# A change to a kernel

A Trainium2 kernel in raw Bass. Each change is traced through the code before it is run; then its result is given, and at the end why.

## The inputs

From the reference program:

~~~python
D_MODEL = 1024
BATCH = 1
SEQ = 1024
DEPTH = 2
GRID_W = 64
EPS = 1e-6
A_HEADS = 8
A_HEAD_DIM = D_MODEL // 16
A_WIDTH = A_HEADS * A_HEAD_DIM
CONV_WIDTH = 3
B_GROUPS = 4
B_GROUP_DIM = D_MODEL // 8
B_WIDTH = B_GROUPS * B_GROUP_DIM
EVEN_IN = 4 * A_WIDTH + 2 * B_WIDTH
EVEN_MIX = A_WIDTH + B_WIDTH
HEAD_DIM = 128
N_HEADS = D_MODEL // HEAD_DIM
N_KV_HEADS = N_HEADS // 4
Q_WIDTH = N_HEADS * HEAD_DIM
KV_WIDTH = N_KV_HEADS * HEAD_DIM
ODD_IN = 2 * Q_WIDTH + 2 * KV_WIDTH
ROPE_THETA = 10000.0
Q_BLOCK = 128
N_EVEN = (DEPTH + 1) // 2
N_ODD = DEPTH // 2
DEPTH_2 = 1
D_MIX = 2 * D_MODEL
D_POOL = D_MIX // 2
D_MLSTM = D_MIX - D_POOL
POOL_WINDOWS = (2, 4, 8, 16)
N_POOL_GROUPS = len(POOL_WINDOWS)
POOL_GROUP_DIM = D_POOL // N_POOL_GROUPS
N_HEADS_2 = 4
HEAD_DIM_2 = D_MLSTM // N_HEADS_2
QKV_BLOCK = 4
N_QKV_BLOCKS = D_MLSTM // QKV_BLOCK
CONV_WIDTH_2 = 5
CHUNK = 128
N_DIRS = 2
NEG_INF = -1e30
_drawn_inputs = setup_inputs
def setup_inputs(seed=0):
    out = dict(first_inputs(seed))
    for name, value in second_inputs(seed + 1).items():
        if name != "x":
            out[name + "_2"] = value
    return out
def setup_inputs(seed=0):
    import zlib
    import numpy as np
    out = dict(_drawn_inputs(seed))
    spreads = {}
    factors = {'norm_odd': 8.0, 'q_gain': 8.0, 'k_gain': 8.0, 'conv_b_2': 4.996}
    for name, (base, spread) in spreads.items():
        noise = np.random.default_rng([zlib.crc32(name.encode()), seed]).standard_normal(out[name].shape)
        drawn = base * np.exp(spread * noise) if base else spread * noise
        out[name] = __import__('jax').numpy.asarray(drawn.astype(out[name].dtype))
    for name, factor in factors.items():
        out[name] = (out[name] * factor).astype(out[name].dtype)
    return out
~~~

## The kernel

This version passes the check below. Parts that the changes do not touch are left out, as marked.

~~~python
from contextlib import ExitStack
import numpy as np
import concourse.bass as bass
from concourse import mybir
P = 128
S = 1024
D = 1024
KT = D // P
HALF = 512
EPS = 1e-6
F32 = mybir.dt.float32
F32R = mybir.dt.float32r
# ... lines 13 to 15 left out
AB = 4
# ... lines 17 to 23 left out
PAD = 8
MH = 4
MD = 256
VE = MD + 1
CH = S // P
NDIR = 2
TAPS2 = 5
NEG = -1e30
# ... lines 32 to 38 stand in the diff
AFTER_P1 = {"P1": -1, "P5": 1, "P6": 2, "P2": 3, "P7": 4, "P3": 5}
SUM_OF = {"P5": 0, "P6": 1, "P7": 2, "P3": 3}
def place(q, name):
    if name == "P4":
        return 7 * q + (7 if q < PAIRS - 1 else 6)
    return max(7 * q + AFTER_P1[name], 0)
def own_blocks(q, name):
    if name == "P4":
        return 3 * q + (4 if q < PAIRS - 1 else 3)
    if q == 0:
        return 1 if name == "P1" else 2
    return 3 * q + (0 if name == "P1" else 2)
def casts(u):
# ... lines 52 to 61 stand in the diff
Y3_UNITS = [(e, i) for i in range(2) for e in range(3)] + [(e, i) for e in range(3, KT) for i in range(2)]
HI_SLOT = (0, 1, 4, 5, 6, 7, 2, 3) + tuple(range(KT, 2 * KT))
PARAMS = {}
_at = 0
for _name, _n in (("norm_even", 8), ("conv_w", 12), ("norm_odd", 8), ("final_norm", 8), ("norm_in", 8),
                  ("norm_out", 8), ("q_gain", 2), ("k_gain", 2), ("pool_scale", 8), ("conv_w2", 40),
                  ("conv_b2", 8), ("mh_norm", 8), ("skip", 8)):
    PARAMS[_name] = _at
    _at += _n
N_PARAMS = _at
def linker(eng, step):
    count = {}
    def link(instruction, semaphore=None):
        semaphore = step if semaphore is None else semaphore
        instruction.then_inc(semaphore, 1)
        count[id(semaphore)] = count.get(id(semaphore), 0) + 1
        eng.wait_ge(semaphore, count[id(semaphore)])
    def signal(semaphore):
        eng.sem_inc(semaphore, 1)
        count[id(semaphore)] = count.get(id(semaphore), 0) + 1
    return link, signal
def build(nc, x_t, weight_units, channel_params, ident_in, dft_d, dft_s, rope, edge, block_mask,
          qkv_blocks, gate_w, gate_b, pool_w, reset_mask, out):
    ctx = ExitStack()
    with ctx:
        def sem(name):
            return ctx.enter_context(nc.semaphore(name))
# ... lines 89 to 101 left out
        at = [-(-nc.sbuf_base // 32) * 32]
# ... lines 103 to 126 left out
        op_hi = keep("op_hi", [P, KT, S], F32R)
# ... lines 128 to 143 left out
        at[0] = tail_start
        spec = keep("spec", [P, RADIX, 2 * P])
        sz_b = keep("sz_b", [P, S])
# ... lines 147 to 149 left out
        at[0] = phase_start
        cmb_hi = keep("cmb_hi", [P, 2, QUAD, HALF], F32R)
        cmb_raw = nc.alloc_sbuf_tensor_at("cmb_raw", [P, 2, QUAD, HALF], F32, offset=at[0])
        cmb_lo = keep("cmb_lo", [P, 2, QUAD, HALF], F32R)
        y_a = keep("y_a", [P, 2, S])
# ... lines 155 to 159 left out
        cv = ax_sb
# ... lines 161 to 165 left out
        second_row = (ax_sb[:, :], sz_b[:, :], y_a[:, 1, :])
        y1_in = [bu_row, parts_row, spec_rows[:, 0:S], spec_rows[:, S:2 * S], flat(tab_s[:, 0, :, :]), flat(tab_s[:, 1, :, :]),
                 y_a[:, 0, :], y_a[:, 1, :]]
        left, right = slice(0, HALF), slice(HALF, S)
        operands = {"P1": (op_hi[:, 0:QUAD, left], op_lo[:, 0:QUAD, left]), "P2": (op_hi[:, QUAD:KT, left], op_lo[:, QUAD:KT, left]),
                    "P3": (op_hi[:, QUAD:KT, right], op_lo[:, QUAD:KT, right]), "P5": (cmb_hi[:, 0], cmb_lo[:, 0]),
                    "P6": (xa_cmb[:, 0:QUAD, left], xa_cmb[:, 0:QUAD, right]), "P7": (cmb_hi[:, 1], cmb_lo[:, 1]),
                    "P4": (xa_cmb[:, QUAD:KT, right], xa_cmb[:, QUAD:KT, left])}
        at[0] = op_start
# ... lines 175 to 184 left out
        at[0] = rest_start
# ... lines 186 to 195 left out
        at[0] = rest_start
# ... lines 197 to 206 left out
        at[0] = op_start + 4 * S * (2 * KT - 4)
# ... lines 208 to 212 left out
        at[0] = phase_start
# ... lines 214 to 234 left out
        at[0] = op_start
# ... lines 236 to 242 left out
        at[0] = op_start + 4 * S * (2 * KT - 2)
# ... lines 244 to 247 left out
        at[0] = phase_start + 4 * KT * (2 * S + 4)
# ... lines 249 to 264 left out
        at[0] = phase_start + 4 * KT * (2 * S + 4)
        b_row = keep("b_row", [36, S])
        a_row = keep("a_row", [36, S])
        at[0] = y_d_start + 4 * 2 * S
# ... lines 269 to 274 left out
        at[0] = rows_start
        g_rows = keep("g_rows", [32, S])
        at[0] = rows_start
# ... lines 278 to 282 left out
        at[0] = op_start
# ... lines 284 to 291 left out
        pair = [ctx.enter_context(nc.psum_tensor(f"pair{i}", [P, S], F32)) for i in range(2)]
# ... lines 293 to 297 left out
        w_hi_done = sem("w_hi_done")
# ... lines 299 to 302 left out
        block_made, product_done, sum_made, sum_low = sem("block_made"), sem("product_done"), sem("sum_made"), sem("sum_low")
        copied, c22_added = sem("copied"), sem("c22_added")
# ... lines 305 to 319 left out
        bu_ready, parts_ready, fft1_done = sem("bu_ready"), sem("parts_ready"), sem("fft1_done")
        spec_ready, fft2_done = sem("spec_ready"), sem("fft2_done")
        ax_ready, silu_b, silu_a = sem("ax_ready"), sem("silu_b"), sem("silu_a")
        scaled_b, scaled_a = sem("scaled_b"), sem("scaled_a")
# ... lines 324 to 362 left out
        def wait_job(eng, job):
            eng.wait_ge(unit_done, plain(last_unit(job) + 1))
# ... lines 365 to 374 left out
        OP0 = {"even": 0, "y1": KT, "odd": 2 * KT, "y2": 3 * KT, "in": 4 * KT, "y3": 5 * KT}
        UNIT0 = {"even": BASE[0], "y1": BASE[1], "odd": BASE[2], "y2": BASE[3], "in": BASE[4], "y3": BASE[5]}
        Y0 = {"y1": 0, "y2": KT, "y3": 2 * KT}
        Y_DRAM = {"y1": y1_dram, "y2": y2_dram, "y3": y3_dram}
        THROUGH = {"y1": KT - 2, "y2": KT - 1, "y3": 2 * KT - 2}
        STORED = {"y1": (0, 0), "y2": (3, 3), "y3": (7, 6)}
        def stored(layer, n):
            return 16 * (STORED[layer][n % 2] + n // 2 + 1)
        def back(layer, k):
            before = {"y1": 0, "y2": int(k < THROUGH["y1"]),
                      "y3": int(k % KT < THROUGH["y1"]) + int(k % KT < THROUGH["y2"])}[layer]
# ... lines 386 to 388 left out
        def side_bank(h, n):
            if h >= 1:
                return pair[1][:, 0:HALF]
            return (pair[1][:, 0:HALF], pair[1][:, HALF:S], aux[:, 0:HALF], aux[:, HALF:S],
                    pair[0][:, 0:HALF], pair[0][:, HALF:S])[n]
        def bank(job):
            return (job + (job >= BASE[5])) % 2
        def space(job):
            return aux[:, 0:S] if job == BASE[5] + 2 else pair[bank(job)][:, :]
        def accumulator(q, name):
            if name == "P2":
                return pair[0][:, 0:HALF]
            if name in ("P5", "P3"):
# ... lines 402 to 408 stand in the diff
        DEEP = QT * (HEADS - 1)
        def square_parts(h):
            return q_hi[:, h % 2, HALF:S], q_lo[:, h % 2, HALF:S]
        def weights_of(m):
            return (pt_b_hi, pt_b_lo) if m > DEFERRED and m % 2 == 0 else (pt_hi, pt_lo)
        PREP = 6
        FIRST_PREP = (0, 1, 2, 4, 5, 3)
        def prep_bank(h, n):
            if h >= 1 or n in (0, 2):
                return aux[:, 0:S]
            return pair[0][:, :] if n == 5 else aux[:, S:2 * S]
# ... lines 420 to 445 left out
        def _(sp):
            loaded = [0]
            def weights_to(n):
                for u in range(loaded[0], min(n, UNITS)):
                    if FAST <= u - RAW < BASE[1]:
                        sp.wait_ge(block_made, own_blocks((u - RAW - FAST) // 2, "P4"))
                    elif u >= RAW:
# ... lines 453 to 455 left out
            def store_y(layer, n, buf):
                if n < THROUGH[layer]:
                    sp.wait_ge(y_made, Y0[layer] + n + 1)
                    sp.dma_start(Y_DRAM[layer][n], buf[:, n % 2, :]).then_inc(y_stored[n % 2], 16)
            def load_y(layer, k, buf, slots):
                sp.wait_ge(y_stored[k % 2], stored(layer, k))
                if k >= slots:
                    sp.wait_ge(op_ready, OP0[layer] + k - slots + 1)
# ... lines 464 to 479 left out
            def load_y1(k):
                sp.wait_ge(y_stored[k % 2], stored("y1", k))
                sp.dma_start(y1_in[k], y1_dram[k]).then_inc(y_in[k], 16)
            for j in range(AB - 1):
                weights_to(6 * j + 10)
                store_y("y1", 2 * j, y_a)
                store_y("y1", 2 * j + 1, y_a)
            weights_to(BASE[1])
            sp.wait_ge(parts_ready, AB)
            load_y1(0)
            sp.wait_ge(fft1_done, AB)
            load_y1(1)
            weights_to(BASE[1] + 2)
            sp.wait_ge(fft2_done, AB)
            for k in range(2, THROUGH["y1"]):
                load_y1(k)
            weights_to(BASE[1] + 4)
            sp.wait_ge(product_done, place(PAIRS - 1, "P6") + 1)
            for k in range(QUAD):
                sp.dma_start(xa[:, k, :], x_t[k]).then_inc(x_loaded[k], 16)
            sp.wait_ge(product_done, place(PAIRS - 1, "P4") + 1)
            for k in range(QUAD, KT):
# ... lines 502 to 508 left out
            for h in range(HEADS):
                weights_to(min(BASE[2] + 12 + 2 * h, BASE[3] + 4))
                store_y("y2", h, y_b)
                if h == HEADS - 2:
                    sp.wait_ge(unit_done, plain(BASE[3]))
                    for k in range(THROUGH["y2"]):
# ... lines 515 to 521 left out
            sp.wait_ge(op_ready, OP0["y2"] + KT)
# ... lines 523 to 638 left out
            for k in range(KT + 4, THROUGH["y3"]):
                load_y("y3", k, xf, KT)
            weights_to(BASE[5] + 6)
            for k in range(KT):
                if k < 6:
                    sp.wait_ge(op_ready, OP0["y3"] + KT + k + 1)
                elif k == 6:
# ... lines 646 to 657 left out
        def _(pool):
            def split(u):
                pool.wait_ge(w_loaded[u % RAW], 16 * (u // RAW + 1))
                if u in (BASE[1], BASE[1] + 1):
                    pool.wait_ge(product_done, place(PAIRS - 1, ("P7", "P4")[u % 2]) + 1)
                elif u >= 2:
# ... lines 664 to 691 left out
            def block(q, name):
                at, u = place(q, name), FAST + 2 * q
# ... lines 694 to 696 left out
                    pool.wait_ge(sum_made, 4 * q + SUM_OF[name] + 1)
                    src = w_sum[:, SUM_OF[name] % 3, :]
                elif name == "P4":
                    pool.wait_ge(w_loaded[(u + 1) % RAW], 16 * ((u + 1) // RAW + 1))
                    src = w_raw[:, (u + 1) % RAW, HALF:S]
                else:
                    pool.wait_ge(w_loaded[u % RAW], 16 * (u // RAW + 1))
                    src = w_raw[:, u % RAW, 0:HALF] if name == "P1" else w_raw[:, u % RAW, HALF:S]
# ... lines 705 to 711 stand in the diff
                    pool.tensor_tensor(lo, src, hi, ALU.subtract).then_inc(block_made, 1)
            for u in range(2, FAST):
                split(u)
            block(0, "P1")
            for q in range(PAIRS):
                if q >= 1:
                    block(q, "P1")
                    block(q - 1, "P4")
                block(q, "P5")
                block(q, "P6")
                block(q, "P2")
                block(q, "P7")
                block(q, "P3")
            block(PAIRS - 1, "P4")
# ... lines 726 to 730 left out
            def scaled(h, n, d):
# ... lines 732 to 738 left out
                elif h >= 1:
# ... lines 740 to 756 left out
        def _(pe):
            def unit(u, job, hi, lo, layer, kt0=0, wait_operand=False, first=True, last=True, slots=None, read=None, between=None,
# ... lines 759 to 765 left out
                for k in range(KT):
                    if wait_operand:
                        pe.wait_ge(op_ready, OP0[layer] + kt0 + k + 1)
# ... lines 769 to 771 left out
                    elif read is not None:
# ... lines 773 to 789 left out
            def high_products(u, k, hi, slot, acc=None, first=True):
                acc = pair[bank(u)] if acc is None else acc
# ... lines 792 to 796 left out
            def low_products(u, k, lo, last, acc=None, kt0=0):
                acc = pair[bank(u)] if acc is None else acc
# ... lines 799 to 803 left out
            def first_pair(u, layer, hi, lo, slots=tuple(range(KT)), last=True, free=None, between=None, begun=0,
# ... lines 805 to 807 left out
                for k in range(begun, KT):
                    pe.wait_ge(hi_ready, OP0[layer] + k + 1)
# ... lines 810 to 812 left out
                if free is not None:
                    free()
                for k in range(ahead):
                    high_products(u + 1, k, hi, slots[k])
                for k in range(KT):
                    pe.wait_ge(op_ready, OP0[layer] + k + 1)
# ... lines 819 to 840 left out
            def half_products(u, job, half, hi, lo, kt0, first, last, between=None):
                cols = slice(half * HALF, (half + 1) * HALF)
                for k in range(KT):
# ... lines 844 to 846 left out
                    for n, (w, x) in enumerate(((wh, hi[:, slot, cols]), (wh, lo[:, kt0 + k, cols]),
                                                (wl, hi[:, slot, cols]))):
                        mm = pe.matmul(pair[bank(job)][:, cols], w, x, start=(first and k == 0 and n == 0),
# ... lines 850 to 873 left out
            for half in range(2):
# ... lines 875 to 879 left out
                for n, (w, x) in enumerate(((w_hi, op_hi), (w_hi, op_lo), (w_lo, op_hi))):
                    pe.matmul(pair[0][:, cols], w[:, 0, 0:P], x[:, 0, cols], start=(n == 0), stop=False)
            for k in range(1, KT + LAG):
                if k < KT:
# ... lines 884 to 886 left out
                    mm = unit_tile(0, 0, op_hi, op_lo, k)
                    if k == KT - 1:
                        mm.then_inc(unit_done, 1)
                if k >= LAG:
# ... lines 891 to 894 left out
                    mm = unit_tile(1, 1, op_hi, op_lo, k - LAG)
            mm.then_inc(unit_done, 1)
            norm_stats(0, acc_a, aux[:, 0:S])
            def fft_channels(j):
                pe.wait_ge(parts_ready, j + 1)
                if j == 0:
                    pe.wait_ge(tables_in, 48)
                    pe.wait_ge(rstd_ready, 1)
                else:
                    pe.wait_ge(y_made, 2 * j - 1)
                for k1 in range(HALF_SET):
                    o = aux[:, k1 * 2 * P:(k1 + 1) * 2 * P]
                    if k1 % 4 == 0:
                        mm = pe.matmul(o, parts[:, k1 // 4, :], tab_d[:, 0, :], start=True, stop=True)
                    else:
                        pe.matmul(o, parts[:, 2 * k1, :], tab_d[:, 0, :], start=True, stop=False)
                        mm = pe.matmul(o, parts[:, 2 * k1 + 1, :], tab_d[:, 1, :], start=False, stop=True)
                mm.then_inc(fft1_done, 1)
            def fft_time(j):
                pe.wait_ge(spec_ready, j + 1)
                for k1 in range(RADIX):
                    o = aux[:, k1 * P:(k1 + 1) * P]
                    pe.matmul(o, spec[:, k1, 0:P], tab_s[:, 0, k1, :], start=True, stop=False)
                    mm = pe.matmul(o, spec[:, k1, P:2 * P], tab_s[:, 1, k1, :], start=False, stop=True)
                mm.then_inc(fft2_done, 1)
            def product(q, name):
# ... lines 921 to 923 left out
                first = name in ("P1", "P2", "P5")
# ... lines 925 to 928 left out
                if name == "P1":
                    pe.wait_ge(pair_free[1], FAST // 2 + max(q - 1, 0))
                elif name in ("P5", "P2"):
                    pe.wait_ge(pair_free[0], FAST // 2 + q)
                elif name == "P6":
                    pe.wait_ge(copied, copy_at(q, "P1"))
                elif name == "P7":
                    pe.wait_ge(copied, copy_at(q, "P6"))
                elif name == "P3":
                    pe.wait_ge(copied, copy_at(q, "P5"))
                else:
                    pe.wait_ge(c22_added, q + 1)
                if q == 0 and name in ("P5", "P6", "P7", "P4"):
                    pe.wait_ge(cmb_low, ("P5", "P6", "P7", "P4").index(name) + 1)
                for k in range(QUAD):
                    cols = slice(col0 + k * P, col0 + (k + 1) * P)
                    for n, (w, x) in enumerate(((w_hi, hi), (w_hi, lo), (w_lo, hi))):
                        mm = pe.matmul(accumulator(q, name), w[:, half, cols], x[:, k, :],
                                       start=(first and k == 0 and n == 0),
                                       stop=(k == QUAD - 1 and n == 2), skip_group_check=(not first))
# ... lines 949 to 963 stand in the diff
                if turn_of == 1:
# ... lines 965 to 972 stand in the diff
                unit(BASE[1] + e, BASE[1] + e, op_hi, op_lo, "y1")
            def v_transpose(g):
                pe.wait_ge(vt_ready, g + 1)
                if g >= 1:
                    pe.wait_ge(v_ready, g)
                for t in range(QT):
                    mm = pe.transpose(aux[:, 2 * HALF + t * P:2 * HALF + (t + 1) * P],
# ... lines 980 to 995 left out
            def piece(h, which, c, quarters):
# ... lines 997 to 999 left out
                if quarters[0] == 0:
# ... lines 1001 to 1003 left out
                    elif h >= 1:
# ... lines 1005 to 1046 left out
            def turn(t):
# ... lines 1048 to 1052 left out
                for k in range(QT):
                    mm = pe.transpose(pair[0][:, k * P:(k + 1) * P],
                                      prob[:, t % 2, k * P:(k + 1) * P], ident[:, :])
                mm.then_inc(t_done, 1)
            def weigh_half(m, half):
# ... lines 1058 to 1063 left out
                for k in range(half * QT // 2, (half + 1) * QT // 2):
                    for n, (v, p) in enumerate(((v_hi, p_hi), (v_hi, p_lo), (v_lo, p_hi))):
                        mm = pe.matmul(pair[1][:, HALF:HALF + 2 * P], v[:, g, k, :], p[:, k, :],
# ... lines 1067 to 1081 left out
            def beside(t):
# ... lines 1083 to 1100 left out
                elif i >= 4:
                    piece(h + 1, 1, (i - 4) // 2, (3,) if i % 2 else (0, 1, 2))
            for t in range(QT * HEADS):
# ... lines 1104 to 1111 left out
                elif t + 3 < QT * HEADS:
# ... lines 1113 to 1119 left out
                if h == HEADS - 1 and i >= QT - 3:
# ... lines 1121 to 1123 left out
                    for k in {QT - 3: (0, 1), QT - 2: (2,), QT - 1: (3, 4)}[i]:
                        pe.wait_ge(hi_ready, OP0["y2"] + k + 1)
# ... lines 1126 to 1134 left out
            first_pair(BASE[3], "y2", opb_hi, opb_lo, free=values_read, begun=5, acc=aux[:, 0:S])
# ... lines 1136 to 1175 left out
            for t in range(KT):
                unit(BASE[4] + t, BASE[4] + t, op_hi, op_lo, "in", wait_operand=(t == 0))
# ... lines 1178 to 1204 left out
            for g in range(4):
                def within(i):
                    if g == 0 and i == 2:
                        gate_halves()
                    elif i >= 2:
                        mix(g, i - 2)
                for i in range(4):
                    unit(BASE[4] + 8 + 4 * g + i, BASE[4] + 8 + 4 * g + i, op_hi, op_lo, "in",
# ... lines 1213 to 1220 left out
            for t in range(KT):
                unit(BASE[4] + 24 + t, BASE[4] + 24 + t, op_hi, op_lo, "in")
# ... lines 1223 to 1236 left out
            def prepare(h, n):
                if h == 0:
                    order = FIRST_PREP.index(n)
                    if order in (2, 3, 5):
                        pe.wait_ge(prep_act, (1, 2, 0, 4)[order - 2])
                    if order == 4:
# ... lines 1243 to 1286 left out
            def inside(h, m):
# ... lines 1288 to 1296 left out
                mm = pe.matmul(pair[0][:, d * HALF:d * HALF + VE], kw_t[:, h % 2, d, c * P:(c + 1) * P],
# ... lines 1298 to 1301 left out
            for h in range(MH):
                for m in range(NDIR * CH):
# ... lines 1304 to 1306 left out
                    if n >= 1:
                        pe.wait_ge(state_ready, NDIR * ((CH - 1) * h + n - 1) + d + 1)
                        pe.wait_ge(cq_ready, NDIR * ((CH - 1) * h + n - 1) + d + 1)
                        for i in range(2):
                            mm = pe.matmul(pair[0][:, d * HALF:d * HALF + VE], cq[:, n % 2, d, i, :],
# ... lines 1312 to 1315 left out
                    elif h + 1 < MH:
# ... lines 1317 to 1350 left out
            first_pair(BASE[5], "y3", o_hi, o_lo, HI_SLOT, last=False, free=scan_read, between=turn_last, ahead=KT)
            for n, (e, i) in enumerate(Y3_UNITS):
                if n == 3:
                    pe.wait_ge(w_split, plain(BASE[5] + n + 1))
                    for k in range(KT):
                        pe.wait_ge(hi_ready, OP0["y3"] + KT + k + 1)
                        high_products(BASE[5] + n, k, o_hi, HI_SLOT[KT + k], pair[bank(BASE[5])], first=False)
                    for k in range(KT):
                        pe.wait_ge(op_ready, OP0["y3"] + KT + k + 1)
                        mm = low_products(BASE[5] + n, k, o_lo, True, pair[bank(BASE[5])], kt0=KT)
                    mm.then_inc(unit_done, 1)
                elif 2 <= n < 2 * KT - 2:
# ... lines 1363 to 1366 left out
        def _(act):
            link, signal = linker(act, act_step)
# ... lines 1369 to 1385 left out
            def y3_hi(k):
                src = xf[:, k % KT, :] if k < 6 or KT <= k < THROUGH["y3"] else (bm_b if k < KT else out_last)[:, k % 2, :]
                y_hi("y3", k, src, o_hi, HI_SLOT[k])
            def y_hi(layer, k, src, hi, slot=None):
                if layer == "y1":
                    act.wait_ge(product_done, place(PAIRS - 1, "P1" if k < QUAD else "P3") + 1)
                else:
                    act.wait_ge(unit_done, plain(UNIT0[layer]))
                if k < THROUGH[layer]:
                    act.wait_ge(y_in[k % KT], back(layer, k))
                else:
                    act.wait_ge(y_made, Y0[layer] + k + 1)
                link(act.activation(hi[:, k if slot is None else slot, :], src, ACT.Copy), hi_ready)
# ... lines 1399 to 1404 left out
            link(act.activation(op_hi[:, 0, 0:HALF], xa[:, 0, 0:HALF], ACT.Copy, scale=col("norm_even", 0)), x_half_hi)
            act.wait_ge(x_loaded[0], 16)
            link(act.activation(op_hi[:, 0, HALF:S], xa[:, 0, HALF:S], ACT.Copy, scale=col("norm_even", 0)), hi_ready)
            for k in range(KT):
                if k + 1 < KT:
                    act.wait_ge(x_loaded[k + 1], 16)
                    gained(k + 1, xa, "norm_even", op_hi)
                square(0, k, xa, sq_a, acc_a)
            norm_ahead()
            act.wait_ge(op_ready, QUAD)
            for k in range(QUAD):
                link(act.activation(xa[:, k, HALF:S], xa[:, k, HALF:S], ACT.Copy, scale=col("norm_even", k)), copied)
            wait_job(act, 0)
            link(act.activation(bu_row, pair[0][:, :], ACT.Copy), bu_ready)
            signal(pair_free[0])
            wait_job(act, 1)
            link(act.activation(ax_sb[:, :], pair[1][:, :], ACT.Copy), ax_ready)
            signal(pair_free[1])
# ... lines 1423 to 1428 left out
            link(act.activation(xa_cmb[:, 0:QUAD, 0:HALF], xa[:, 0:QUAD, HALF:S], ACT.Copy), copied)
            act.wait_ge(cmb_summed, 4)
            link(act.activation(xa_cmb[:, QUAD:KT, HALF:S], xa[:, QUAD:KT, 0:HALF], ACT.Copy), copied)
            wait_job(act, 3)
            link(act.activation(sz_b[:, :], pair[1][:, :], ACT.Copy), ax_ready)
            signal(pair_free[1])
            def product_copy(q, name, dst):
                act.wait_ge(product_done, place(q, name) + 1)
                link(act.activation(dst, accumulator(q, name), ACT.Copy), copied)
            def copy_p1(q):
                j, kind = mixer_of(q)
# ... lines 1440 to 1446 stand in the diff
            def copy_u2(q):
                product_copy(q, "P6", first_row[mixer_of(q)[1]][:, HALF:S])
            def copy_p5(q):
                j, kind = mixer_of(q)
                if kind == 0:
                    act.wait_ge(y_made, 2 * j)
                elif kind == 2 and j >= 1:
                    act.wait_ge(y_stored[1], stored("y1", 2 * j - 1))
                product_copy(q, "P5", second_row[kind][:, HALF:S])
            def spectrum(j):
                act.wait_ge(fft1_done, j + 1)
                if j >= 1:
                    act.wait_ge(fft2_done, j)
                sets = aux[:, :].rearrange("p (k c m) -> p k c m", k=RADIX, c=2)
                full = spec[:, :, :].rearrange("p k (c m) -> p k c m", c=2)
                link(act.activation(full[:, 0:HALF_SET], sets[:, 0:HALF_SET], ACT.Copy))
                for k1 in range(HALF_SET, RADIX):
                    link(act.activation(full[:, k1, :, 1:P], sets[:, RADIX - k1, :, P - 1:0:-1], ACT.Copy))
                link(act.activation(full[:, HALF_SET:RADIX, :, 0], sets[:, RADIX - HALF_SET:0:-1, :, 0], ACT.Copy),
                     spec_ready)
            def fourier_gate(j):
                act.wait_ge(scaled_b, j + 1)
                link(act.activation(sz_b[:, :], sz_b[:, :], ACT.Silu), silu_b)
# ... lines 1470 to 1495 stand in the diff
                y_hi("y1", k, y1_in[k], op_hi)
            act.wait_ge(op_ready, OP0["y1"] + KT)
            for e in range(KT):
                act.wait_ge(x_done, e + 1)
                gained(e, xa, "norm_odd", opb_hi)
                square(1, e, xa, sq_a, acc_a)
            act.wait_ge(acc_ready, (KT - 1) * 2)
# ... lines 1503 to 1505 left out
            act.wait_ge(op_ready, OP0["odd"] + KT)
# ... lines 1507 to 1510 left out
            def raw_swap(cols):
# ... lines 1512 to 1514 left out
                signal(raw_ready)
# ... lines 1516 to 1544 left out
            def q_sums(h, c):
                act.wait_ge(qstat, KV_HEADS + 2 * h + c + 1)
                link(act.activation(rstd_b[:, columns(c)], side_bank(h, 2 + c), ACT.Copy))
                signal(bg_free)
# ... lines 1549 to 1552 left out
            def gate_silu(h):
                act.wait_ge(scaled_b, AB + 2 * h + 2)
# ... lines 1555 to 1562 left out
            def turned(t):
# ... lines 1564 to 1567 left out
                link(act.activation(weights_of(m)[0][:, :, (t % 2) * P:(t % 2 + 1) * P],
                                     pair[0][:, :].rearrange("p (k q) -> p k q", k=QT),
# ... lines 1570 to 1579 left out
            for t in range(QT * HEADS):
# ... lines 1581 to 1603 left out
                if not beside and i >= 3:
                    y_hi("y2", i - 3, opb_raw[:, i - 3, :], opb_hi)
            for k in range(QT - 3, KT - 1):
                y_hi("y2", k, opb_raw[:, k, :], opb_hi)
            y_hi("y2", KT - 1, y_b[:, (KT - 1) % 2, :], opb_hi)
            for k in range(KT):
                act.wait_ge(x_done, KT + k + 1)
                link(act.activation(op_hi[:, k, :], xc[:, k, :], ACT.Copy, scale=gain_both[:, k:k + 1]), hi_ready)
# ... lines 1612 to 1646 left out
            def pool_weights_hi(g):
# ... lines 1648 to 1654 left out
                signal(pw_split)
# ... lines 1656 to 1664 left out
            for n in range(KT):
# ... lines 1666 to 1670 left out
                act.wait_ge(scaled_a, AB + n + 1)
# ... lines 1672 to 1693 left out
            def take(h, n):
# ... lines 1695 to 1703 left out
                elif n < 4:
# ... lines 1705 to 1744 left out
            def norm_step(h, c):
# ... lines 1746 to 1749 left out
                if c == CH - 1:
                    signal(ln_done)
# ... lines 1752 to 1762 left out
            def sum_copy(h, m):
# ... lines 1764 to 1768 left out
                link(act.activation(num_a[:, n % 2, d, :], pair[0][:, d * HALF:d * HALF + VE],
# ... lines 1770 to 1821 left out
        def _(dve):
            link, signal = linker(dve, dve_step)
# ... lines 1824 to 1829 left out
            def low(k, full, op0, hi=None, lo=None):
                dve.wait_ge(hi_ready, op0 + k + 1)
                low_part((op_lo if lo is None else lo)[:, k, :], full,
                         (op_hi if hi is None else hi)[:, k, :], op_ready)
# ... lines 1834 to 1844 left out
            def free(unit_no):
                signal(pair_free[unit_no % 2])
# ... lines 1847 to 1853 left out
            for half, (made, done) in enumerate(((x_half_hi, x_half_op), (hi_ready, op_ready))):
                cols = slice(half * HALF, (half + 1) * HALF)
                dve.wait_ge(made, 1)
                link(dve.scalar_tensor_tensor(out=op_lo[:, 0, cols], in0=xa[:, 0, cols], scalar=col("norm_even", 0),
                                              in1=op_hi[:, 0, cols], op0=ALU.mult, op1=ALU.subtract), done)
            gained_low(1, xa, col("norm_even", 1), 0, op_hi, op_lo)
            for k in range(KT):
                if k + 2 < KT:
                    gained_low(k + 2, xa, col("norm_even", k + 2), 0, op_hi, op_lo)
# ... lines 1863 to 1872 left out
            for k in range(QUAD):
                dve.wait_ge(copied, k + 1)
                gained_sum(cmb_raw[:, 0, k, :], k, left, xa[:, k, right], ALU.subtract)
            signal(cmb_summed)
            for k in range(QUAD):
                gained_sum(cmb_raw[:, 1, k, :], QUAD + k, right, xa[:, k, right], ALU.subtract)
            signal(cmb_summed)
            for k in range(QUAD):
                gained_sum(xa[:, k, right], QUAD + k, right, cmb_raw[:, 0, k, :], ALU.add)
            signal(cmb_summed)
            for k in range(QUAD):
                gained_sum(xa[:, QUAD + k, left], QUAD + k, left, xa[:, k, right], ALU.subtract)
            signal(cmb_summed)
            dve.wait_ge(copied, QUAD + 1)
            link(dve.scalar_tensor_tensor(out=cmb_lo[:, 0], in0=cmb_raw[:, 0], scalar=-1.0, in1=cmb_hi[:, 0],
                                          op0=ALU.mult, op1=ALU.subtract), cmb_low)
            def weight_sum(q, n):
                u = FAST + 2 * q
                e0, e1 = w_raw[:, u % RAW, :], w_raw[:, (u + 1) % RAW, :]
                if n == 0:
                    dve.wait_ge(w_loaded[u % RAW], 16 * (u // RAW + 1))
                    dve.wait_ge(w_loaded[(u + 1) % RAW], 16 * ((u + 1) // RAW + 1))
                    link(dve.tensor_tensor(w_sum[:, 0, :], e1[:, 0:HALF], e1[:, HALF:S], ALU.add), sum_made)
                elif n == 1:
                    link(dve.tensor_tensor(w_sum[:, 1, :], w_sum[:, 0, :], e0[:, 0:HALF], ALU.subtract), sum_made)
                elif n == 2:
                    link(dve.tensor_tensor(w_sum[:, 2, :], e0[:, 0:HALF], e1[:, 0:HALF], ALU.subtract), sum_made)
                else:
                    link(dve.tensor_tensor(w_sum[:, 0, :], e0[:, HALF:S], w_sum[:, 1, :], ALU.subtract), sum_made)
            def sum_low_part(q, name):
                at = place(q, name)
                half, cols = ring(at) // 2, slice(ring(at) % 2 * HALF, (ring(at) % 2 + 1) * HALF)
                dve.wait_ge(w_hi_done, FAST + at + 1)
                link(dve.tensor_tensor(w_lo[:, half, cols], w_sum[:, SUM_OF[name] % 3, :], w_hi[:, half, cols], ALU.subtract),
                     sum_low)
            dve.wait_ge(rstd_ready, 1)
            def by_token(x, src):
                link(dve.tensor_tensor(x, src, rstd_a[:, :], ALU.mult))
            R2 = float(np.sqrt(0.5))
            def fold_parts(j):
                by_token(bu_row, bu_row)
                link(dve.tensor_tensor(fold[:, 0:4, :], bu[:, 0:4, :], bu[:, 4:8, :], ALU.add))
                link(dve.tensor_tensor(fold[:, 4:8, :], bu[:, 0:4, :], bu[:, 4:8, :], ALU.subtract))
                if j >= 1:
                    dve.wait_ge(fft1_done, j)
                link(dve.tensor_tensor(bu[:, 0:2, :], fold[:, 0:2, :], fold[:, 2:4, :], ALU.add))
                link(dve.tensor_tensor(parts[:, 4:6, :], fold[:, 0:2, :], fold[:, 2:4, :], ALU.subtract))
                link(dve.tensor_tensor(bu[:, 2, :], fold[:, 5, :], fold[:, 7, :], ALU.subtract))
                link(dve.tensor_tensor(bu[:, 3, :], fold[:, 5, :], fold[:, 7, :], ALU.add))
                link(dve.tensor_tensor(parts[:, 0, :], bu[:, 0, :], bu[:, 1, :], ALU.add))
                link(dve.tensor_tensor(parts[:, 1, :], bu[:, 0, :], bu[:, 1, :], ALU.subtract))
                def combine(dst, a, scale, b, op, done=None):
                    link(dve.scalar_tensor_tensor(out=dst, in0=a, scalar=scale, in1=b, op0=ALU.mult, op1=op), done)
                combine(parts[:, 2, :], bu[:, 2, :], R2, fold[:, 4, :], ALU.add)
                combine(parts[:, 3, :], bu[:, 3, :], R2, fold[:, 6, :], ALU.add)
                combine(parts[:, 6, :], bu[:, 2, :], -R2, fold[:, 4, :], ALU.add)
                combine(parts[:, 7, :], bu[:, 3, :], R2, fold[:, 6, :], ALU.subtract, parts_ready)
            def convolve(j):
                by_token(u_pad[:, 1:S + 1], u_pad[:, 1:S + 1])
                link(dve.tensor_scalar(cv[:, :], u_pad[:, 0:S], col("conv_w", 3 * j), None, ALU.mult))
                for tap in (1, 2):
                    link(dve.scalar_tensor_tensor(out=cv[:, :], in0=u_pad[:, tap:tap + S],
                                                scalar=col("conv_w", 3 * j + tap), in1=cv[:, :],
                                                op0=ALU.mult, op1=ALU.add))
                by_token(cv[:, :], cv[:, :])
            def fourier_output(j):
                dve.wait_ge(fft2_done, j + 1)
                dve.wait_ge(silu_b, j + 1)
                if j >= 1:
                    dve.wait_ge(y_stored[0], stored("y1", 2 * j - 2))
                link(dve.tensor_tensor(y_a[:, 0, :].rearrange("p (k2 k1) -> p k1 k2", k1=RADIX),
                                aux[:, 0:S].rearrange("p (k1 k2) -> p k1 k2", k1=RADIX),
                                sz_b[:, :].rearrange("p (k2 k1) -> p k1 k2", k1=RADIX),
                                ALU.mult), y_made)
            def conv_output(j):
                dve.wait_ge(silu_a, j + 1)
                link(dve.tensor_tensor(y_a[:, 1, :], cv[:, :], y_a[:, 1, :], ALU.mult), y_made)
            def add_c11(q):
                dst = first_row[mixer_of(q)[1]][:, left]
                dve.wait_ge(copied, copy_at(q, "P1"))
                dve.wait_ge(product_done, place(q, "P2") + 1)
                link(dve.tensor_tensor(dst, accumulator(q, "P2"), dst, ALU.add))
            def add_c22(q):
                dst = second_row[mixer_of(q)[1]][:, right]
                dve.wait_ge(copied, copy_at(q, "P5"))
                dve.wait_ge(product_done, place(q, "P7") + 1)
                link(dve.tensor_tensor(dst, accumulator(q, "P7"), dst, ALU.add), c22_added)
            def add_c12(q):
                dst = first_row[mixer_of(q)[1]][:, right]
                dve.wait_ge(copied, copy_at(q, "P6"))
                dve.wait_ge(product_done, place(q, "P3") + 1)
                link(dve.tensor_tensor(dst, accumulator(q, "P3"), dst, ALU.add))
                signal(pair_free[0])
            def take_c21(q):
                dst = second_row[mixer_of(q)[1]]
                dve.wait_ge(product_done, place(q, "P4") + 1)
                link(dve.tensor_tensor(dst[:, left], accumulator(q, "P4"), rstd_a[:, left], ALU.mult))
                signal(pair_free[1])
# ... lines 1971 to 1999 stand in the diff
                add_c11(q)
# ... lines 2001 to 2009 stand in the diff
                    weight_sum(q + 1, 2)
                    weight_sum(q + 1, 3)
# ... lines 2012 to 2037 stand in the diff
                            low(k, y1_in[k], OP0["y1"])
                    conv_output(j)
            for k in range(THROUGH["y1"], KT):
                low(k, y1_in[k], OP0["y1"])
            def add_residual(unit0, k, x):
                job = unit0 + k
                wait_job(dve, job)
                src = aux[:, 0:S] if job == BASE[3] else space(job)
                link(dve.tensor_tensor(x[:, k, :], src, x[:, k, :], ALU.add), x_done)
                signal(pair_free[bank(job)])
            for k in range(KT):
                dve.wait_ge(x_loaded[k], 32)
                add_residual(BASE[1], k, xa)
                gained_low(k, xa, col("norm_odd", k), OP0["odd"], opb_hi, opb_lo)
# ... lines 2052 to 2071 left out
            for g in range(KV_HEADS):
                u = BASE[2] + 2 * g
                wait_job(dve, u)
                by_token(q_raw[:, 0, :], pair[u % 2][:, :])
                signal(q_scaled)
                free(u)
# ... lines 2078 to 2082 left out
                by_token(prob[:, g, :], pair[u % 2][:, :])
                signal(vt_ready)
                free(u)
# ... lines 2086 to 2098 left out
            def q_token_half(h, c):
# ... lines 2100 to 2106 left out
                signal(bg_free)
                if c == 1:
                    signal(pair_free[u % 2])
            def z_token_half(h, c):
# ... lines 2111 to 2116 left out
                link(dve.tensor_tensor(sz_q[:, h % 2, cols], side_bank(h, 4 + c), rstd_a[:, cols], ALU.mult),
                     scaled_b)
                signal(bg_free)
                if c == 1:
                    signal(pair_free[u % 2])
# ... lines 2122 to 2135 left out
            def turned_low(t):
# ... lines 2137 to 2139 left out
                low_part(p_lo[:, :, cols], pair[0][:, :].rearrange("p (k q) -> p k q", k=QT),
                         p_hi[:, :, cols], pt_ready)
            def gate_values(n):
                h, m = n // 4, n % 4
                dve.wait_ge(pv_done, n + 1)
                if m == 0:
                    dve.wait_ge(silu_b, AB + h + 1)
# ... lines 2147 to 2149 left out
                link(dve.tensor_tensor(y_b[:, h % 2, cols], pair[1][:, HALF:HALF + 2 * P],
                                sz_q[:, h % 2, cols], ALU.mult), yq_done)
                if m == 3:
                    signal(y_made)
# ... lines 2154 to 2164 left out
            for t in range(QT * HEADS):
# ... lines 2166 to 2180 left out
                elif t + 2 < QT * HEADS:
# ... lines 2182 to 2200 left out
            for k in range(KT - 1):
                low(k, opb_raw[:, k, :], OP0["y2"], opb_hi, opb_lo)
            low(KT - 1, y_b[:, (KT - 1) % 2, :], OP0["y2"], opb_hi, opb_lo)
# ... lines 2204 to 2207 left out
            for k in range(KT):
                dve.wait_ge(x_loaded[k], 48)
                add_residual(BASE[3], k, xc)
                gained_low(k, xc, gain_both[:, k:k + 1], OP0["in"], op_hi, op_lo)
# ... lines 2212 to 2224 left out
            def token_scaled(u, dst, done=None):
                wait_job(dve, u)
                link(dve.tensor_tensor(dst, pair[u % 2][:, :], rstd_g[:, :], ALU.mult), done)
                free(u)
# ... lines 2229 to 2243 left out
            for t in range(KT):
# ... lines 2245 to 2262 left out
                signal(conv_done)
            dve.wait_ge(c_ready, KT)
            for g, w in enumerate(WINDOWS):
                left = (w - 1) // 2
                right = w - 1 - left
                for i in range(2):
# ... lines 2269 to 2289 left out
                    if i == 0:
# ... lines 2291 to 2293 left out
                        signal(pw_split)
                for i in range(2):
# ... lines 2296 to 2298 left out
                    token_scaled(BASE[4] + 10 + 4 * g + i, sz_p[:, :], scaled_a)
                    dve.wait_ge(mix_done, 3 * g + 2 + i)
                    dve.wait_ge(silu_a, AB + n + 1)
                    if n >= 2:
                        dve.wait_ge(y_stored[n % 2], stored("y3", n - 2))
                    elif n == 1:
# ... lines 2305 to 2340 left out
            signal(bm_made)
            signal(row_dve)
# ... lines 2343 to 2347 left out
            signal(row_dve)
            link(dve.tensor_tensor(by_chunk(i_row), by_chunk(i_row),
                                 end_row[:, :].unsqueeze(2).broadcast_to([36, CH, P]), ALU.add))
            signal(row_dve)
# ... lines 2352 to 2358 left out
            signal(bd_made)
# ... lines 2360 to 2374 left out
            signal(ones_made)
# ... lines 2376 to 2404 left out
            def statistics(h, c, last):
                link(dve.bn_stats(bn6[:, c, :], h_tok[h][:, c, :]))
                link(dve.bn_aggr(bn2[:, h % 2, c, :], bn6[:, c, :]))
                if last:
                    signal(bn_ready)
            def divide(h, n, d):
# ... lines 2411 to 2413 left out
                if n < CH // 2:
                    link(dve.tensor_scalar(h_tok[h][:, c, :], num, rec, None, ALU.mult))
                    signal(h_done)
# ... lines 2417 to 2419 left out
                signal(h_done)
# ... lines 2421 to 2437 left out
            def y_low(k):
                src = xf[:, k % KT, :] if k < 6 or KT <= k < THROUGH["y3"] else (bm_b if k < KT else out_last)[:, k % 2, :]
                dve.wait_ge(hi_ready, OP0["y3"] + k + 1)
# ... lines 2441 to 2454 left out
            for h in range(MH):
                for n in range(CH):
# ... lines 2457 to 2459 left out
                    elif h >= 1:
# ... lines 2461 to 2502 left out
            def last_sum(half):
                cols = slice(half * HALF, (half + 1) * HALF)
                dve.wait_ge(half_done, half + 1)
                link(dve.tensor_tensor(xf[:, KT - 1, cols], pair[bank(BASE[5] + KT - 1)][:, cols],
# ... lines 2507 to 2615 left out
~~~

## The check

Each version is built for the chip and then run in the instruction-level simulator with its race detector on. The run must end, and the outputs must be finite and agree with the reference within bounds. A version can fail by a data race, a semaphore race, a deadlock, NaN or inf, wrong values, a read of memory that it has not written, or a refusal by the build. The simulator fills memory that was never written with NaN and refuses most reads of bytes that still belong to an earlier tile. The race detector takes semaphore waits and drains, with what follows from them, as order. Queue order serves between TensorE's matmuls and transposes, except in the row-tile case below; on another engine it does not order a compute instruction's write after an earlier compute instruction's read, whatever the distance. It also counts as data races, when nothing orders them, two engines on one PSUM bank and 32-partition quadrant, reads included; two matmuls from different row tiles of one tiling mode into one bank and quadrant; and two Pool instructions in which different Q7 cores both read or both write the same 16 partitions, the cores being counted from each operand's start partition. A wait on an engine's compute instruction covers its earlier compute instructions. Most reads of SBUF or PSUM bytes last written under another tensor's name are refused, padding included.

## Change 1, to the kernel above

~~~diff
--- before.py
+++ after.py
@@ -32,7 +32,7 @@
 EVEN_IN, EVEN_OUT, ODD_IN, ODD_OUT, SEC_IN, SEC_OUT = 24, 8, 20, 8, 32, 16
 BASE = np.cumsum([0, EVEN_IN, EVEN_OUT, ODD_IN, ODD_OUT, SEC_IN, SEC_OUT]).tolist()
 UNITS = BASE[-1]
-FAST = 4
+FAST = 6
 PAIRS = (EVEN_IN - FAST) // 2
 QUAD = KT // 2
 RING_STEP = 8
@@ -52,10 +52,10 @@
     return plain(u + 1) + (7 * PAIRS if u >= BASE[1] else 0)
 COPIES = 2 * QUAD
 def copy_at(q, name):
-    order = ("P1", "P6", "P5") if q % 3 == 1 else ("P1", "P5", "P6")
+    order = ("P1", "P6", "P5") if q % 3 == 0 else ("P1", "P5", "P6")
     return COPIES + 3 * q + order.index(name) + 1
 def ring(at):
-    return (at + (2 if at >= RING_STEP else 0)) % 4
+    return (at + (1 if at >= RING_STEP else 0)) % 4
 def plain(n):
     return n - max(0, min(n, BASE[1]) - FAST)
 HALF_SET = RADIX // 2 + 1
@@ -402,7 +402,7 @@
                 return pair[0][:, HALF:S]
             return pair[1][:, (q % 2) * HALF:(q % 2 + 1) * HALF]
         def mixer_of(q):
-            return (q + 2) // 3, (q + 2) % 3
+            return q // 3 + 1, q % 3
         def updates(d):
             return pair[1][:, :] if d else aux[:, S:2 * S]
         DEFERRED = 4 * (HEADS - 1) - 1
@@ -705,7 +705,7 @@
                 if at < 4:
                     pool.wait_ge(unit_done, FAST - 1 + half)
                 else:
-                    pool.wait_ge(product_done, at - 1 if at - RING_STEP in (0, 1) else at - 3)
+                    pool.wait_ge(product_done, at - 2 if at - RING_STEP in (0, 1, 2) else at - 3)
                 pool.tensor_copy(hi, src).then_inc(w_hi_done, 1)
                 if name not in SUM_OF:
                     pool.wait_ge(w_hi_done, FAST + at + 1)
@@ -949,15 +949,16 @@
                 mm.then_inc(product_done, 1)
             for u in range(2, FAST):
                 unit(u, u, op_hi, op_lo, "even")
+                if u == FAST - 2:
+                    fft_channels(0)
+            fft_time(0)
             for q in range(PAIRS):
                 j, turn_of = mixer_of(q)
                 product(q, "P1")
                 if q >= 1:
                     product(q - 1, "P4")
                 product(q, "P5")
-                if q == 1:
-                    fft_time(0)
-                elif q >= 3 and turn_of == 2:
+                if turn_of == 2:
                     fft_time(j)
                 product(q, "P6")
                 product(q, "P2")
@@ -965,8 +966,6 @@
                     fft_channels(j)
                 product(q, "P7")
                 product(q, "P3")
-                if q == 0:
-                    fft_channels(0)
             product(PAIRS - 1, "P4")
             first_pair(BASE[1], "y1", op_hi, op_lo)
             for e in range(2, KT):
@@ -1440,7 +1439,7 @@
                 if kind == 0:
                     act.wait_ge(parts_ready, j)
                 elif kind == 1:
-                    act.wait_ge(c22_added, q - 1)
+                    act.wait_ge(c22_added, max(q - 1, 1))
                 else:
                     act.wait_ge(parts_ready, j + 1)
                 product_copy(q, "P1", first_row[kind][:, 0:HALF])
@@ -1470,26 +1469,28 @@
             def conv_gate(j):
                 act.wait_ge(scaled_a, j + 1)
                 link(act.activation(y_a[:, 1, :], y_a[:, 1, :], ACT.Silu), silu_a)
-            copy_p1(0)
-            copy_p5(0)
-            copy_u2(0)
+            spectrum(0)
             fourier_gate(0)
-            spectrum(0)
-            for q in range(1, PAIRS):
+            conv_gate(0)
+            for q in range(PAIRS):
                 j, kind = mixer_of(q)
                 copy_p1(q)
                 if kind == 0:
-                    conv_gate(j - 1)
+                    if j >= 2:
+                        conv_gate(j - 1)
                     copy_u2(q)
                     copy_p5(q)
                     continue
                 if kind == 2:
                     fourier_gate(j)
                 copy_p5(q)
+                if q == PAIRS - 1:
+                    for k in range(2):
+                        y_hi("y1", k, y1_in[k], op_hi)
                 copy_u2(q)
                 if kind == 1:
                     spectrum(j)
-            for k in range(THROUGH["y1"]):
+            for k in range(2, THROUGH["y1"]):
                 y_hi("y1", k, y1_in[k], op_hi)
             conv_gate(AB - 1)
             for k in range(THROUGH["y1"], KT):
@@ -1971,29 +1972,38 @@
                 link(dve.tensor_tensor(dst[:, right], dst[:, right], rstd_a[:, right], ALU.mult))
             dve.wait_ge(ax_ready, 1)
             by_token(ax_sb[:, :], ax_sb[:, :])
-            for n in range(3):
-                weight_sum(0, n)
             wait_job(dve, 2)
             link(dve.tensor_tensor(u_pad[:, 1:S + 1], pair[0][:, :], ax_sb[:, :], ALU.mult))
             free(2)
+            dve.wait_ge(bu_ready, 1)
+            fold_parts(0)
+            convolve(0)
             dve.wait_ge(copied, QUAD + 3)
             link(dve.tensor_tensor(xa_cmb[:, 0:QUAD, right], xa[:, 0:QUAD, right], xa_cmb[:, 0:QUAD, left], ALU.subtract),
                  cmb_low)
+            wait_job(dve, 4)
+            link(dve.tensor_tensor(cv[:, :], pair[0][:, :], cv[:, :], ALU.mult))
+            free(4)
+            for n in range(3):
+                weight_sum(0, n)
+            dve.wait_ge(ax_ready, 2)
+            by_token(sz_b[:, :], sz_b[:, :])
+            signal(scaled_b)
             dve.wait_ge(copied, QUAD + 2)
             link(dve.tensor_tensor(cmb_lo[:, 1], cmb_raw[:, 1], cmb_hi[:, 1], ALU.subtract), cmb_low)
             sum_low_part(0, "P5")
+            wait_job(dve, 5)
+            by_token(y_a[:, 1, :], pair[1][:, :])
+            signal(scaled_a)
+            free(5)
             sum_low_part(0, "P6")
             weight_sum(0, 3)
-            convolve(0)
+            fourier_output(0)
+            conv_output(0)
+            sum_low_part(0, "P7")
             dve.wait_ge(copied, QUAD + 4)
             link(dve.tensor_tensor(xa_cmb[:, QUAD:KT, left], xa[:, QUAD:KT, left], xa_cmb[:, QUAD:KT, right], ALU.subtract),
                  cmb_low)
-            sum_low_part(0, "P7")
-            dve.wait_ge(bu_ready, 1)
-            fold_parts(0)
-            dve.wait_ge(ax_ready, 2)
-            by_token(sz_b[:, :], sz_b[:, :])
-            signal(scaled_b)
             for q in range(PAIRS):
                 j, kind = mixer_of(q)
                 sum_low_part(q, "P3")
@@ -2001,9 +2011,16 @@
                 if q + 1 < PAIRS:
                     weight_sum(q + 1, 0)
                     weight_sum(q + 1, 1)
+                else:
+                    fourier_output(j)
+                    for k in range(2):
+                        low(k, y1_in[k], OP0["y1"])
                 add_c22(q)
                 if q + 1 < PAIRS:
                     sum_low_part(q + 1, "P5")
+                else:
+                    for k in range(2, QUAD):
+                        low(k, y1_in[k], OP0["y1"])
                 add_c12(q)
                 if q + 1 < PAIRS:
                     sum_low_part(q + 1, "P6")
@@ -2012,26 +2029,19 @@
                 if kind == 0:
                     fold_parts(j)
                     take_c21(q)
-                    if q + 1 < PAIRS:
-                        sum_low_part(q + 1, "P7")
+                    sum_low_part(q + 1, "P7")
                 elif kind == 1:
                     link(dve.tensor_tensor(u_pad[:, 1:S + 1], u_pad[:, 1:S + 1], ax_sb[:, :], ALU.mult))
                     convolve(j)
                     take_c21(q)
-                    if q + 1 < PAIRS:
-                        sum_low_part(q + 1, "P7")
+                    sum_low_part(q + 1, "P7")
                     signal(scaled_b)
                 else:
                     link(dve.tensor_tensor(cv[:, :], ab_row, cv[:, :], ALU.mult))
-                    if j == AB - 1:
-                        fourier_output(j)
-                        for k in range(QUAD):
-                            low(k, y1_in[k], OP0["y1"])
                     take_c21(q)
-                    if q + 1 < PAIRS:
-                        sum_low_part(q + 1, "P7")
                     signal(scaled_a)
                     if j < AB - 1:
+                        sum_low_part(q + 1, "P7")
                         fourier_output(j)
                     else:
                         for k in range(QUAD, THROUGH["y1"]):
~~~

### Trace

1. Hunks in order.
 - `FAST` 4→6, so `PAIRS` 10→9.
 - `copy_at` and `ring`: copy order and the w_hi/w_lo slots.
 - `mixer_of`: q=0→(1,0), q=8→(3,2).
 - Pool: `product_done` wait in `block`.
 - PE: fft_channels(0) after unit 4, fft_time(0) after unit 5 (aux).
 - ACT: `max(q - 1, 1)`; spectrum(0) and gates of mixer 0 before the loop; y_hi for k=0,1 before the last copy_u2.
 - DVE: mixer 0 straight from pair[0]/pair[1] (cv, y_a); fourier_output(3) and `low` moved up in q=8.

2. Slots. Places: P1(0)=0, P5 1, P6 2, P2 3, P7 4, P3 5, P1(1)=6, P4(0)=7, P5(1)=8. With +1 from 8 on, places 0..7 take slots 0,1,2,3,0,1,2,3; 8→1, 9→2, 10→3, 11→0, 12→1. Earlier owners of 8, 9, 10 are products 5, 6, 7, needing counts 6, 7, 8, which is `at - 2`. Place 11 reuses product 4; `at - 3`=8 covers it. Place 12 reuses 8 and needs 9. Below 4, half 0 needs unit 4 (count 5=`FAST - 1`), half 1 unit 5 (6). All match.

3. Does the end of the ring suit unit splits 24 and 25? For q=8: P2 59→0, P7 60→1, P3 61→2, P4 62→3. Half 0 ends with P7 and half 1 with P4, as `("P7", "P4")[u % 2]` asks.

4. Counts. pair_free[0]: units 0, 2, 4 give 3; P5(q)/P2(q) ask 3+q, and add_c12 adds one per q. pair_free[1]: units 1, 3, 5 give 3; P1(0) asks 3, P1(3) asks 5, met by take_c21(0) and (1). Totals per bank are 3+9=12, the same as 2+10. `plain(25)`=25-18=7, after six plain units. own_blocks(8,"P4")=27=3·9.

5. Copy order. For kind 0 ACT runs copy_p1, copy_u2, copy_p5, and `q % 3 == 0` is now exactly kind 0. For the others it is P1, P5, P6. At q=8 the y_hi links count hi_ready, not copied, so copy_at stays right.

6. Prologue, cycle question. PE: unit 4 needs `free(2)` from DVE, which comes before fold_parts(0). fft_channels(0) needs parts_ready 1, and fold_parts(0) waits only on bu_ready 1. Unit 5 needs ACT's unit 3 copy, which precedes spectrum(0). spectrum(0) waits fft1_done 1; fft_time(0) waits spec_ready 1. DVE gives scaled_b 1 after wait_job 4 and the sums; fourier_gate(0) follows. sum_low_part(0,"P5") needs Pool's place 1, which needs unit 4 and sum_made 1. scaled_a follows unit 5, then conv_gate(0). sum_low_part(0,"P6") needs unit 5 done. sum_low_part(0,"P7") needs Pool's place 4, which needs product 0; P1(0) follows fft_time(0) with its bank freed by `free(5)`. No cycle. Whether the queue behind `tables_in` could be gated by a product is on left-out lines.

7. cmb_low order: cmb_lo[:,0], xa_cmb right, cmb_lo[:,1], xa_cmb left, which is P5, P6, P7, P4, as the index wait wants. DVE waits copied QUAD+3 before QUAD+2; that is only stricter.

8. Arithmetic of mixer 0. u_pad is raw pair[0] times scaled ax_sb, and convolve(0) scales it, overwrites cv (which is ax_sb, read already) and scales cv. Then cv becomes raw pair[0] times cv, as kind 2 does with ab_row. sz_b and y_a row 1 get one rstd_a each. One PSUM input per instruction, so each is legal on VectorE.

9. aux. rstd_ready covers the norm_stats reader before fft_channels(0). fft_time(0) overwrites what spectrum(0) read, behind spec_ready. fft_channels(1) waits y_made 1, fourier_output(0). spectrum(1) rewrites spec behind fft2_done 1.

10. Are the reused rows free?
 - copy_p1(0) writes bu_row behind parts_ready 1.
 - copy_p5(0) writes ax_sb behind y_made 2, and conv_output(0) is the last reader of cv.
 - copy_p1(1) writes u_pad behind c22_added 1; `q - 1` would have been 0, and add_c22(0) comes after convolve(0).
 - copy_p5(1) writes sz_b with no wait of its own, but that same c22_added 1 stands after fourier_output(0). At q=4, copy_p5(3)'s y_made 4 covers fourier_output(1).
 - copy_p1(2) waits parts_ready 2; copy_p5(2) waits y_stored[1] at 16.

11. First loop trip on DVE. P3 low, sums for q=1, add_c22(0), then P5(1) low, which needs place 8 and product_done 6, i.e. P3(0). P3(0) needs its low part (done) and copied P5. add_c12(0), then P6(1) low: place 9, product_done 7, P1(1). fold_parts(1) comes before take_c21(0), whose P4(0) waits c22_added 1. w_sum slot 0 is overwritten by weight_sum(1,0) only after P3(0) low, slot 2 after P7(0) low. Consistent.

12. Middle trip, q=2 to 3. conv_output(1) closes DVE's q=2 and waits silu_a 2, given by conv_gate(1) after copy_p1(3). P1(3) needs take_c21(1) only. SP's store of rows 2 and 3 follows weights_to(16), which already holds the units of q=3 and q=4. conv_gate(0) is not repeated, since `if j >= 2` skips it at q=0.

13. Last trip. DVE: P3 low, add_c11(8), fourier_output(3): needs fft2_done 4 (after P5(8)), silu_b 4 (fourier_gate(3) before copy_p5(8)) and y_stored[0]=48. Then low(0), low(1) need y_hi(0), y_hi(1). These need P1(8) done and load_y1(0), load_y1(1), which wait parts_ready 4, fft1_done 4 and units up to 23 loaded, all earlier than q=8. Next copy_u2(8), P7(8), add_c22(8). low(2), low(3) need load_y1(2..3), after units 24 and 25 are loaded and fft2_done 4; P4(8)'s c22_added 9 is already signalled by then. y_hi(4) waits P3(8), which needs copied P5 only. The order closes without a cycle.

14. Does early y_hi overwrite a live operand? It writes op_hi[:,0..1,:]. P2 and P3 read op_hi/op_lo at QUAD:KT, P5 and P7 cmb, P6 and P4 xa_cmb; P1(8) is the last reader of 0:QUAD and is waited for. op_lo follows hi_ready. The load targets bu_row and parts_row are past their last readers by parts_ready 4 and fft1_done 4.

15. Weighing. No printed line breaks. The riskiest new access is the early write of op_hi rows 0 and 1 during the last pair, closed by `act.wait_ge(product_done, place(PAIRS - 1, "P1" if k < QUAD else "P3") + 1)`. Remaining doubt lies in unseen aliases and the loading of the tables. The forecast is that it passes.

Verdict before the run: it passes the check (chance of passing: 83 in 100).

### Result

The version passed the check. It also gave the right result on a Trainium2 chip.

## Why change 1 passed

A near version failed with a data race:

~~~text
RaceCondition: Single-core race (core 0)
WRITE(w_hi_59) without proper synchronization with prior op READ(w_hi_59) which is Pool instruction #111, but this WRITE is only synchronized with Pool instructions through #110.
Prior Instruction I-1024 :  PL TensorTensor wait:S[w_hi_done]>=69 out=[dt.float32r@w_lo_60_set:[[2048, 128], [1, 512]]] in=[dt.float32@w_raw_58_set+3584:[[4096, 128], [1, 512]], dt.float32r@w_hi_59_set:[[2048, 128], [1, 512]]] op=AluOpType.subtract  update:S[block_made]++1
Current Instruction I-1027 :  PL TensorCopy wait:S[product_done]>=61 out=[dt.float32r@w_hi_59_set:[[2048, 128], [1, 1024]]] in=[dt.float32@w_raw_58_set:[[4096, 128], [1, 1024]]]  update:S[w_hi_done]++1
~~~

From that version to this one:

~~~diff
--- before.py
+++ after.py
@@ -56,5 +56,5 @@
     return COPIES + 3 * q + order.index(name) + 1
 def ring(at):
-    return (at + (2 if at >= RING_STEP else 0)) % 4
+    return (at + (1 if at >= RING_STEP else 0)) % 4
 def plain(n):
     return n - max(0, min(n, BASE[1]) - FAST)
@@ -706,5 +706,5 @@
                     pool.wait_ge(unit_done, FAST - 1 + half)
                 else:
-                    pool.wait_ge(product_done, at - 1 if at - RING_STEP in (0, 1) else at - 3)
+                    pool.wait_ge(product_done, at - 2 if at - RING_STEP in (0, 1, 2) else at - 3)
                 pool.tensor_copy(hi, src).then_inc(w_hi_done, 1)
                 if name not in SUM_OF:
~~~

The easiest place to break was the end of the product ring, where unit splits take over `w_hi`. `split` makes unit 24 (half 0) wait for P7 and unit 25 (half 1) for P4, by `("P7", "P4")[u % 2]`. That holds only if P7 is the last user of half 0 and P4 of half 1.

With `PAIRS` 9, P2, P7, P3 and P4 of q=8 have places 59, 60, 61 and 62. `return (at + (1 if at >= RING_STEP else 0)) % 4` gives slots 0, 1, 2, 3, so the waits fit.

The near version kept the 2: slots 1, 2, 3, 0, which puts P4 in half 0. I-1024 waits `w_hi_done` >= 69 = 6+62+1, so it is P4's subtract, reading half 0. I-1027 writes all 1024 columns of that half after `product_done` >= 61, which is P7 only. The message names this pair: I-1027 is synchronized with Pool only through #110, and the reader is #111. By the check's rule, Pool's queue order does not order a write after an earlier read. P4's matmuls, which need count 63, are likely uncovered too.

The earlier kernel was safe with 2: with ten pairs, places 66 to 69 fell in slots 0, 1, 2, 3.

The trace in hindsight. The forecast was right. Step 3 decided it: it recounted slots 0, 1, 2, 3 and matched them to `("P7", "P4")[u % 2]`, the very point where the near version fails.

Two steps overstate. Step 12, "P1(3) needs take_c21(1) only": its block at place 20 also waits for `w_loaded` and `product_done` 17, and `copy_p1(3)` for `parts_ready` 2. Step 13, "P3(8), which needs copied P5 only": it also needs its low part, and on PE it follows P7(8), which waits for the P6 copy. Neither closes a cycle.

Step 6 left the queue behind `tables_in` open, and steps 10 and 15 leaned on aliases left out. The pass shows no deadlock or detected race there; the chip run gave the right result.

To carry over. When the number of passes over a ring of slots changes, recompute which slot and half the last users get, and check that every wait by which the next phase takes over a half names that half's true last user.
